# A change to a kernel

A Trainium2 kernel in Tile for eight cores. Each change is traced through the code before it is run; then its result is given, and at the end why.

## The inputs

From the reference program:

~~~python
D_MODEL = 1024
BATCH = 1
SEQ = 512
DEPTH = 1
MIX_WIDTH = D_MODEL
ATT_WIDTH = MIX_WIDTH // 2
ATT_HEAD_DIM = 64
ATT_HEADS = ATT_WIDTH // ATT_HEAD_DIM
ROT_DIM = ATT_HEAD_DIM // 4
ROPE_THETA = 500000.0
MOBA_BLOCK = 256
MOBA_TOPK = 3
Q_CHUNK = 128
MLSTM_WIDTH = MIX_WIDTH - ATT_WIDTH
MLSTM_HEADS = 4
MLSTM_HEAD_DIM = MLSTM_WIDTH // MLSTM_HEADS
MLSTM_CHUNK = 64
CONV_WIDTH = 4
NORM_EPS = 1e-6
IN_SPLITS = (ATT_WIDTH,) * 4 + (MLSTM_WIDTH,) * 5 + (MLSTM_HEADS,) * 2
kernel_name = 'hybrid_moba_mlstm_block'
_drawn_inputs = setup_float32
def setup_float32(seed: int = 0) -> dict:
    key = jax.random.key(0)
    ks = jax.random.split(key, 12)
    f32 = jnp.float32
    nrm = lambda k, shape: jax.random.normal(k, shape, f32)
    in_cols = sum(IN_SPLITS)
    return {
        'x': nrm(ks[0], (BATCH, SEQ, D_MODEL)),
        'pre_norm_g': 1.0 + 0.05 * nrm(ks[1], (DEPTH, D_MODEL)),
        'w_in': nrm(ks[2], (DEPTH, D_MODEL, in_cols)) * D_MODEL ** -0.5,
        'mlstm_i_bias': 0.1 * nrm(ks[3], (DEPTH, MLSTM_HEADS)),
        'mlstm_f_bias': jnp.linspace(3.0, 6.0, MLSTM_HEADS, dtype=f32)[None, :] + 0.01 * nrm(ks[4], (DEPTH, MLSTM_HEADS)),
        'conv_w': nrm(ks[5], (DEPTH, CONV_WIDTH, 2 * MLSTM_WIDTH)) * CONV_WIDTH ** -0.5,
        'conv_b': 0.01 * nrm(ks[6], (DEPTH, 2 * MLSTM_WIDTH)),
        'attn_out_g': 1.0 + 0.05 * nrm(ks[7], (DEPTH, ATT_WIDTH)),
        'mlstm_out_g': 1.0 + 0.05 * nrm(ks[8], (DEPTH, MLSTM_WIDTH)),
        'w_out': nrm(ks[9], (DEPTH, MIX_WIDTH, D_MODEL)) * MIX_WIDTH ** -0.5,
        'post_norm_g': 1.0 + 0.05 * nrm(ks[10], (DEPTH, D_MODEL)),
    }
def setup_float32(seed=0):
    import zlib
    import numpy as np
    out = dict(_drawn_inputs(seed))
    spreads = {}
    factors = {'mlstm_i_bias': 200.0, 'conv_b': 8.0, 'mlstm_out_g': 12.237, 'attn_out_g': 3.435}
    for name, (base, spread) in spreads.items():
        noise = np.random.default_rng([zlib.crc32(name.encode()), seed]).standard_normal(out[name].shape)
        drawn = base * np.exp(spread * noise) if base else spread * noise
        out[name] = jnp.asarray(drawn.astype(out[name].dtype))
    for name, factor in factors.items():
        out[name] = (out[name] * factor).astype(out[name].dtype)
    return out
def setup_inputs():
    return {k: jnp.asarray(v).astype(jnp.bfloat16) for k, v in setup_float32(0).items()}
~~~

## The kernel

This version passes the check below.

~~~python
import numpy as np
import concourse.bass as bass
from concourse import mybir
F32 = mybir.dt.float32
BF = mybir.dt.bfloat16
A = mybir.AluOpType
AF = mybir.ActivationFunctionType
X = mybir.AxisListType.X
EPS = 1e-6
BIG = 1e30
def input_shard_spec():
    return {}
def _rope_tables():
    import ml_dtypes
    half = 8
    inv = np.power(np.float32(500000.0), -np.arange(half, dtype=np.float32) * np.float32(2.0 / 16))
    ang = np.arange(512, dtype=np.float32)[:, None] * inv[None, :]
    cos, sin = np.cos(ang).T, np.sin(ang).T
    c = np.ones((128, 512), np.float32)
    s = np.zeros((128, 512), np.float32)
    r = np.zeros((128, 128), np.float32)
    for h in range(2):
        o = 64 * h
        c[o : o + 8] = cos
        c[o + 8 : o + 16] = cos
        s[o : o + 8] = sin
        s[o + 8 : o + 16] = sin
        for i in range(8):
            r[o + 8 + i, o + i] = -1.0
            r[o + i, o + 8 + i] = 1.0
    return np.concatenate([c, s, r], axis=1).astype(ml_dtypes.bfloat16)
def kernel(tc, ins, outs):
    with tc.manual_schedule():
        _body(tc, ins, outs)
def _body(tc, ins, outs):
    nc = tc.nc
    x = ins["x"][0]
    w_in = ins["w_in"][0]
    w_out = ins["w_out"][0]
    out = outs[0][0]
    g = nc.gpsimd
    V = nc.vector
    S = nc.scalar
    T = nc.tensor
    from contextlib import ExitStack
    with ExitStack() as es:
        P = es.enter_context(tc.sbuf_pool(name="main", bufs=1))
        PS = es.enter_context(tc.psum_pool(name="psum", bufs=1))
        def sb(shape, dt, name):
            return P.tile(shape, dt, name=name)
        def bank(i, shape, dt=F32):
            return PS.tile(shape, dt, name=f"b{i}")
        xt = sb([128, 4, 1024], BF, "xt")
        xv = x.rearrange("(t p) d -> p t d", p=128)
        wt = sb([128, 8, 770], BF, "wt")
        wv = w_in.rearrange("(k p) c -> p k c", p=128)
        rope = sb([128, 1152], BF, "rope")
        ropeD = nc.inline_tensor(_rope_tables(), name="rope_tab")
        wo = sb([128, 8, 1024], BF, "wo")
        prg = sb([8, 128], BF, "prg")
        prm = sb([12, 128], BF, "prm")
        pbias = sb([128, 2], BF, "pbias")
        pfg = sb([128, 8], F32, "pfg")
        pf = sb([128, 12], F32, "pf")
        gB = sb([128, 512], BF, "gB")
        xres = sb([128, 512], BF, "xres")
        nc.sync.dma_start(out=xt[:, 0, :], in_=xv[:, 0, :])
        nc.sync.dma_start(out=xt[:, 1, :], in_=xv[:, 1, :])
        nc.sync.dma_start(out=prg[:], in_=ins["pre_norm_g"][0].rearrange("(k p) -> k p", p=128))
        for t in range(2, 4):
            nc.sync.dma_start(out=xt[:, t, :], in_=xv[:, t, :])
        warm = sb([128, 512], BF, "warm")
        V.memset(warm[:], 0.0)
        onet = sb([128, 1], F32, "onet")
        epst = sb([128, 1], F32, "epst")
        tmp1 = sb([128, 1], F32, "tmp1")
        V.memset(onet[:], 1.0)
        V.memset(epst[:], EPS)
        S.activation(tmp1[:], onet[:], AF.Sqrt)
        idf = sb([128, 128], F32, "idf")
        idb = sb([128, 128], BF, "idb")
        onesf = sb([128, 128], F32, "onesf")
        g.memset(idf[:], 0.0)
        g.affine_select(out=idf[:], in_=idf[:], compare_op=A.not_equal, fill=1.0, base=0, pattern=[[-1, 128]], channel_multiplier=1)
        V.tensor_copy(idb[:], idf[:])
        g.memset(onesf[:], 1.0)
        pid = nc.partition_id()
        j4 = pid % 4
        base = pid * 128 + (pid // 4) * 1536
        def ldw(gi, pos):
            nc.sync.dma_start(out=wt[:, :, pos * 128 : pos * 128 + 128], in_=wv[:, :, bass.ds(base + 512 * gi, 128)])
        ldw(2, 4)
        with nc.allow_non_contiguous_dma(reason="gate columns"):
            nc.sync.dma_start(out=wt[:, :, 640:641], in_=wv[:, :, bass.ds(4608 + j4, 1)])
            nc.sync.dma_start(out=wt[:, :, 641:642], in_=wv[:, :, bass.ds(4612 + j4, 1)])
        ldw(1, 1)
        ldw(0, 0)
        nc.sync.dma_start(out=rope[:], in_=ropeD[:, :])
        nc.sync.dma_start(out=wt[:, :, 642:770], in_=wv[:, :, bass.ds(j4 * 128 + 1536, 128)])
        nc.sync.dma_start(out=wt[:, :, 384:512], in_=wv[:, :, bass.ds(j4 * 128 + 4096, 128)])
        nc.sync.dma_start(out=wt[:, :, 256:384], in_=wv[:, :, bass.ds(j4 * 128 + 3584, 128)])
        row = lambda ap, n: ap.rearrange("(o p) -> o p", o=n)
        c4 = bass.ds(j4 * 128, 128)
        cw = ins["conv_w"][0].rearrange("j (w c) -> (j w) c", w=2)
        g.dma_start(out=prm[2:10, :], in_=cw[:, c4])
        g.dma_start(out=prm[10:12, :], in_=row(ins["conv_b"][0], 2)[:, c4])
        with nc.allow_non_contiguous_dma(reason="small params"):
            g.dma_start(out=pbias[:, 0:1], in_=ins["mlstm_i_bias"][0, bass.ds(j4, 1)].partition_broadcast(128))
            g.dma_start(out=pbias[:, 1:2], in_=ins["mlstm_f_bias"][0, bass.ds(j4, 1)].partition_broadcast(128))
        g.dma_start(out=prm[0:1, :], in_=row(ins["attn_out_g"][0, c4], 1))
        g.dma_start(out=prm[1:2, :], in_=row(ins["mlstm_out_g"][0, c4], 1))
        wov = w_out.rearrange("(k p) c -> p k c", p=128)
        for q in range(4):
            nc.sync.dma_start(out=wo[:, 2 * q : 2 * q + 2, :], in_=wov[:, 2 * q : 2 * q + 2, :])
        for h in range(2):
            nc.sync.dma_start(out=gB[64 * h : 64 * h + 64, :], in_=ins["post_norm_g"][0, 512 * h : 512 * h + 512].partition_broadcast(64))
            nc.sync.dma_start(out=xres[64 * h : 64 * h + 64, :], in_=x[bass.ds(pid * 64, 64), 512 * h : 512 * h + 512])
        L = sb([128, 128], F32, "L")
        send = sb([128, 8, 130], BF, "send")
        recv = sb([128, 8, 130], BF, "recv")
        def dummies(wp, n):
            for _ in range(n):
                T.matmul(wp[:], warm[:, 0:128], warm[:], start=True, stop=True)
        hT = sb([128, 8, 512], BF, "hT")
        ssA = sb([128, 4], F32, "ssA")
        ssB = sb([128, 4], F32, "ssB")
        lnv = sb([128, 4], F32, "lnv")
        rstd = sb([128, 4], F32, "rstd")
        dgx = sb([128, 4, 128], BF, "dgx")
        junk = sb([128, 512], BF, "junk")
        junk2 = sb([128, 512], BF, "junk2")
        pgp = bank(4, [128, 8], BF)
        wp7 = bank(5, [128, 512])
        dummies(wp7, 6)
        T.transpose(pgp[:], prg[:], idb[0:8, 0:8])
        def stats(t):
            c = slice(t, t + 1)
            S.activation(junk[:], xt[:, t, 0:512], AF.Square, accum_out=ssA[:, c])
            V.tensor_tensor_reduce(junk2[:], xt[:, t, 512:1024], xt[:, t, 512:1024], 1.0 / 1024, EPS, A.mult, A.add, ssB[:, c])
        def root(t):
            c = slice(t, t + 1)
            S.activation(lnv[:, c], ssA[:, c], AF.Sqrt, scale=1.0 / 1024, bias=ssB[:, c])
        def scale(t):
            c = slice(t, t + 1)
            V.reciprocal(rstd[:, c], lnv[:, c])
            V.tensor_scalar(dgx[:, t, :], idb[:], rstd[:, c], None, A.mult)
        def transp(t, tp):
            for k in range(8):
                T.matmul(tp[k // 2][:, k % 2, (t % 2) * 128 : (t % 2) * 128 + 128], xt[:, t, k * 128 : k * 128 + 128], dgx[:, t, :], start=True, stop=True)
        def evac(hf, tp):
            def one(k, eng):
                o = hT[:, k, 256 * hf : 256 * hf + 256]
                i = tp[k // 2][:, k % 2, :]
                if eng is S:
                    S.activation(o, i, AF.Copy, scale=pfg[:, k : k + 1])
                else:
                    eng.tensor_scalar(o, i, pfg[:, k : k + 1], None, A.mult)
            def pair(q, eng):
                o = hT[:, 2 * q : 2 * q + 2, 256 * hf : 256 * hf + 256]
                eng.tensor_tensor(o, tp[q][:], pfg[:, 2 * q : 2 * q + 2].unsqueeze(2).to_broadcast([128, 2, 256]), A.mult)
            one(0, S)
            pair(1, V)
            one(1, S)
            one(4, S)
            pair(3, V)
            one(5, S)
        def projv(vp, hf, nv):
            for t2 in range(2):
                t = 2 * hf + t2
                for k in range(8):
                    T.matmul(vp[:, t2, 0:nv], hT[:, k, t * 128 : t * 128 + 128], wt[:, k, 512 : 512 + nv], start=k == 0, stop=k == 7)
        tp0 = [bank(q, [128, 2, 256]) for q in range(4)]
        stats(0)
        root(0)
        stats(1)
        scale(0)
        root(1)
        transp(0, tp0)
        dummies(wp7, 2)
        stats(2)
        scale(1)
        root(2)
        transp(1, tp0)
        dummies(wp7, 1)
        V.tensor_copy(pfg[:], pgp[:])
        stats(3)
        scale(2)
        root(3)
        scale(3)
        evac(0, tp0)
        tp1 = [bank(4 + q, [128, 2, 256]) for q in range(4)]
        transp(2, tp1)
        transp(3, tp1)
        pfp = bank(0, [128, 12], BF)
        T.transpose(pfp[:], prm[:], idb[0:12, 0:12])
        evac(1, tp1)
        V.tensor_copy(pf[:], pfp[:])
        korder = (0, 2, 3, 1, 4, 6, 7, 5)
        def proj_T(ps, c0, lo=0, hi=8):
            for n in range(lo, hi):
                k = korder[n]
                T.matmul(ps, wt[:, k, c0 : c0 + 128], hT[:, k, :], start=n == 0, stop=n == 7)
        def attn_arm():
            with tc.sbuf_pool(name="attn", bufs=1) as ap:
                N = lambda shape, dt, name: ap.tile(shape, dt, name=name)
                msk = N([128, 512], F32, "msk")
                g.memset(msk[:], 0.0)
                g.affine_select(out=msk[:, 384:512], in_=msk[:, 384:512], compare_op=A.is_ge, fill=-BIG, base=0, pattern=[[-1, 128]], channel_multiplier=1)
                gh = N([128, 1], F32, "gh")
                g.tensor_scalar(gh[:], pf[:, 0:1], 0.5, None, A.mult)
                qh = [N([128, 512], BF, f"qh{h}") for h in range(2)]
                for h in range(2):
                    g.memset(qh[h][64 * (1 - h) : 64 * (1 - h) + 64, :], 0.0)
                g.memset(send[:].bitcast(F32), 0.0)
                vS = N([128, 4, 2, 65], BF, "vS")
                g.memset(vS[:, :, :, 64:65], 1.0)
                gh2 = N([128, 1], F32, "gh2")
                g.tensor_scalar(gh2[:], pf[:, 1:2], 0.25, None, A.mult)
                S.activation(tmp1[:], onet[:], AF.Tanh)
                qb = [N([128, 512], BF, f"qb{w}") for w in range(2)]
                t1 = [N([128, 512], BF, f"t1{w}") for w in range(2)]
                t2 = [N([128, 512], BF, f"t2{w}") for w in range(2)]
                kr = N([128, 512], BF, "kr")
                kps = bank(0, [128, 512])
                proj_T(kps[:], 128)
                S.activation(qb[0][:], kps[:], AF.Copy)
                qps = bank(2, [128, 512])
                proj_T(qps[:], 0, 0, 4)
                rk = bank(1, [128, 512])
                T.matmul(rk[:], rope[:, 1024:1152], qb[0][:], start=True, stop=True)
                proj_T(qps[:], 0, 4, 8)
                S.activation(qb[1][:], qps[:], AF.Copy, scale=0.125)
                V.tensor_tensor(t1[0][:], qb[0][:], rope[:, 0:512], A.mult)
                V.tensor_tensor(t2[0][:], rk[:], rope[:, 512:1024], A.mult)
                V.tensor_tensor(kr[:], t1[0][:], t2[0][:], A.add)
                vp = bank(4, [128, 4, 128])
                projv(vp[:, 0:2, :], 0, 128)
                rq = bank(3, [128, 512])
                T.matmul(rq[:], rope[:, 1024:1152], qb[1][:], start=True, stop=True)
                projv(vp[:, 2:4, :], 1, 128)
                V.tensor_tensor(t1[1][:], qb[1][:], rope[:, 0:512], A.mult)
                V.tensor_tensor(t2[1][:], rq[:], rope[:, 512:1024], A.mult)
                for h in range(2):
                    sl = slice(64 * h, 64 * h + 64)
                    V.tensor_tensor(qh[h][sl, :], t1[1][sl, :], t2[1][sl, :], A.add)
                S.activation(vS[:, :, :, 0:64], vp[:].rearrange("p t (h d) -> p t h d", h=2), AF.Copy)
                thz, thm, tho = (N([128, 512], F32, n) for n in ("thz", "thm", "tho"))
                gz, zg = N([128, 512], F32, "gz"), N([128, 512], F32, "zg")
                azp, mzp, mop = bank(6, [128, 512]), bank(7, [128, 512]), None
                nm, rl = (N([128, 4, 2], F32, n) for n in ("nm", "rl"))
                O = N([128, 4, 128], BF, "O")
                ssq = N([128, 4], F32, "ssq")
                oj = N([128, 128], F32, "oj")
                ops = bank(5, [128, 3, 130])
                order = [(i, h) for i in (3, 2, 1, 0) for h in range(2)]
                ps_, pTs = {}, {}
                def score(n):
                    i, h = order[n]
                    w = 128 * (i + 1)
                    sps = bank(n % 3, [128, 512])
                    T.matmul(sps[:, 0:w], qh[h][:, i * 128 : i * 128 + 128], kr[:, 0:w], start=True, stop=True)
                    sm = N([128, 512], F32, f"sm{n % 3}")
                    V.tensor_tensor_reduce(sm[:, 0:w], sps[:, 0:w], msk[:, 512 - w : 512], -1.0, 3.0e38, A.add, A.min, nm[:, i, h : h + 1])
                    p = N([128, 512], BF, f"p{n % 3}")
                    S.activation(p[:, 0:w], sm[:, 0:w], AF.Exp, scale=-1.0, bias=nm[:, i, h : h + 1])
                    ps_[n] = p
                def trans(n):
                    i, h = order[n]
                    ptp = bank((3, 6)[n % 2], [128, 4, 128], BF)
                    p = ps_[n]
                    for jb in range(i + 1):
                        T.transpose(ptp[:, jb, :], p[:, jb * 128 : jb * 128 + 128], idb[:])
                    pT = N([128, 4, 128], BF, f"pT{n % 2}")
                    if n in (1, 3):
                        S.activation(pT[:, 0 : i + 1, :], ptp[:, 0 : i + 1, :], AF.Copy)
                    else:
                        V.tensor_copy(pT[:, 0 : i + 1, :], ptp[:, 0 : i + 1, :])
                    pTs[n] = pT
                def pv(n):
                    i, h = order[n]
                    o = ops[:, i % 3, :]
                    for jb in range(i + 1):
                        T.matmul(o[:, 65 * h : 65 * h + 65], pTs[n][:, jb, :], vS[:, jb, h, :], start=jb == 0, stop=jb == i)
                    if h == 1:
                        ov = o.rearrange("p (h d) -> p h d", h=2)
                        V.reciprocal(rl[:, i, :].unsqueeze(2), ov[:, :, 64:65])
                        V.tensor_tensor(
                            O[:, i, :].rearrange("p (h d) -> p h d", h=2), ov[:, :, 0:64], rl[:, i, :].unsqueeze(2).to_broadcast([128, 2, 64]), A.mult
                        )
                        S.activation(oj[:], O[:, i, :], AF.Square, accum_out=ssq[:, i : i + 1])
                for n in range(11):
                    if n < 8:
                        score(n)
                    if n in (0, 1):
                        proj_T(azp[:], 642, 4 * n, 4 * n + 4)
                    if n == 2:
                        S.activation(thz[:], azp[:], AF.Tanh, scale=0.5)
                        V.scalar_tensor_tensor(gz[:], thz[:], 1.0, azp[:], A.add, A.mult)
                    if n in (2, 3):
                        proj_T(mzp[:], 384, 4 * n - 8, 4 * n - 4)
                    if n in (4, 5):
                        if n == 4:
                            mop = bank(4, [128, 512])
                            S.activation(thm[:], mzp[:], AF.Tanh, scale=0.5)
                            V.scalar_tensor_tensor(zg[:], thm[:], 1.0, mzp[:], A.add, A.mult)
                        proj_T(mop[:], 256, 4 * n - 16, 4 * n - 12)
                    if n == 6:
                        S.activation(tho[:], mop[:], AF.Tanh, scale=0.5)
                        g.tensor_scalar(tho[:], tho[:], 1.0, gh2[:, 0:1], A.add, A.mult)
                        g.tensor_tensor(send[:, :, 64:128], tho[:].rearrange("p (d t) -> p d t", d=8), zg[:].rearrange("p (d t) -> p d t", d=8), A.mult)
                    if 2 <= n < 10:
                        trans(n - 2)
                    if n >= 3:
                        pv(n - 3)
                tps = bank(7, [128, 512], BF)
                for i in (3, 2, 1, 0):
                    T.transpose(tps[:, i * 128 : i * 128 + 128], O[:, i, :], idb[:])
                sv = send[:].rearrange("p (t h) f -> p t h f", h=2)
                for h in range(2):
                    sl = slice(64 * h, 64 * h + 64)
                    V.tensor_copy(sv[sl, :, h, 128:129], ssq[sl, :].unsqueeze(2))
                for h in range(2):
                    sl = slice(64 * h, 64 * h + 64)
                    V.tensor_tensor(sv[sl, :, h, 129:130], ssq[sl, :].unsqueeze(2), sv[sl, :, h, 128:129], A.subtract)
                V.scalar_tensor_tensor(
                    send[:, :, 0:64], tps[:].rearrange("p (d t) -> p d t", d=8), gh[:, 0:1], gz[:].rearrange("p (d t) -> p d t", d=8), A.mult, A.mult
                )
                dummies(bank(0, [128, 512]), 4)
        def mlstm_arm():
            with tc.sbuf_pool(name="ml", bufs=1) as ap:
                N = lambda shape, dt, name: ap.tile(shape, dt, name=name)
                U = N([128, 128], F32, "U")
                tri = N([128, 128], F32, "tri")
                zero = N([128, 1], F32, "zero")
                bias2 = N([128, 2], F32, "bias2")
                vS = N([128, 4, 129], BF, "vS")
                onesb = N([128, 512], BF, "onesb")
                ub, dg = {}, {}
                for pos in (1, 0):
                    ub[pos] = N([128, 515], BF, f"ub{pos}")
                    dg[pos] = N([128, 5, 128], BF, f"dg{pos}")
                g.tensor_copy(bias2[:], pbias[:])
                g.affine_select(out=U[:], in_=onesf[:], compare_op=A.is_ge, fill=0.0, base=0, pattern=[[1, 128]], channel_multiplier=-1)
                g.memset(zero[:], 0.0)
                g.memset(ub[1][:, 0:3], 0.0)
                g.memset(ub[0][:, 0:3], 0.0)
                g.memset(onesb[:], 1.0)
                g.memset(vS[:, :, 128:129], 1.0)
                def taps(pos):
                    g.tensor_tensor(
                        dg[pos][:], idf[:].unsqueeze(1).to_broadcast([128, 5, 128]), pf[:, 2 + pos : 12 : 2].unsqueeze(2).to_broadcast([128, 5, 128]), A.mult
                    )
                taps(1)
                g.memset(tri[:], BIG)
                g.affine_select(out=tri[:], in_=tri[:], compare_op=A.is_gt, fill=0.0, base=0, pattern=[[-1, 128]], channel_multiplier=1)
                taps(0)
                gp = N([128, 2, 4], F32, "gp")
                sp = N([128, 4], F32, "sp")
                vraw = N([128, 4, 128], F32, "vraw")
                vsum = N([128, 4], F32, "vsum")
                nvm = N([128, 4], F32, "nvm")
                S.activation(tmp1[:], onet[:], AF.Softplus)
                vps = []
                for b in range(2):
                    vps.append(bank(b, [128, 2, 130]))
                    projv(vps[b], b, 130)
                    V.tensor_tensor(
                        gp[:, :, 2 * b : 2 * b + 2], vps[b][:, :, 128:130].rearrange("p t w -> p w t"), bias2[:].unsqueeze(2).to_broadcast([128, 2, 2]), A.add
                    )
                S.activation(sp[:], gp[:, 1, :], AF.Softplus, scale=-1.0)
                S.activation(tmp1[:], onet[:], AF.Tanh)
                kps = bank(4, [128, 512])
                cum = N([128, 4], F32, "cum")
                V.tensor_tensor_scan(cum[:, 0:3], onesf[:, 0:3], sp[:, 0:3], 0.0, A.mult, A.add)
                for k in range(8):
                    if k == 4:
                        sm = bank(6, [128, 16])
                        T.matmul(sm[:, 0:4], U[:], sp[:], start=True, stop=False)
                        T.matmul(sm[:, 1:4], onesf[:], cum[:, 0:3], start=False, stop=True)
                    proj_T(kps[:], 128, k, k + 1)
                acol, Bc = N([128, 4], F32, "acol"), N([128, 4], F32, "Bc")
                V.tensor_tensor(acol[:], gp[:, 0, :], sm[:, 0:4], A.add)
                V.tensor_copy(Bc[:], sm[:, 0:4])
                for t in range(4):
                    S.activation(vraw[:, t, :], vps[t // 2][:, t % 2, 0:128], AF.Copy, accum_out=vsum[:, t : t + 1])
                g.tensor_scalar(nvm[:], vsum[:], -1.0 / 128, None, A.mult)
                g.tensor_tensor(vS[:, :, 0:128], vraw[:], nvm[:].unsqueeze(2).to_broadcast([128, 4, 128]), A.add)
                S.activation(ub[1][:, 3:515], kps[:], AF.Copy)
                aB = bank(7, [128, 512])
                for t in range(4):
                    T.matmul(aB[:, t * 128 : t * 128 + 128], acol[:, t : t + 1].to_broadcast([128, 128]), idf[:], start=True, stop=True)
                qps = bank(2, [128, 512])
                proj_T(qps[:], 0)
                Mr = N([128, 512], F32, "Mr")
                V.tensor_tensor_scan(Mr[:], aB[:], zero[:, 0:1].to_broadcast([128, 512]), 0.0, A.max, A.max)
                th, r, cps = {}, {}, {}
                for pos in (1, 0):
                    th[pos] = N([128, 512], F32, f"th{pos}")
                    r[pos] = N([128, 512], BF, f"r{pos}")
                def conv(pos):
                    cps[pos] = bank(3 + 2 * pos, [128, 512])
                    T.matmul(cps[pos][:], dg[pos][:, 4, :], onesb[:], start=True, stop=False)
                    for jj in range(4):
                        T.matmul(cps[pos][:], dg[pos][:, jj, :], ub[pos][:, jj : jj + 512], start=False, stop=jj == 3)
                def silu(pos):
                    V.scalar_tensor_tensor(r[pos][:], th[pos][:], 1.0, cps[pos][:], A.add, A.mult)
                MD = N([128, 4, 128], F32, "MD")
                E = N([128, 4, 640], F32, "E")
                mt, em = N([128, 4], F32, "mt"), N([128, 4], F32, "em")
                def off(j):
                    S.activation(E[:, j, 128 : 512 - 128 * j], Mr[:, (j + 1) * 128 :], AF.Exp, scale=-1.0, bias=acol[:, j : j + 1])
                off(0)
                for j in range(4):
                    V.scalar_tensor_tensor(MD[:, j, :], Mr[:, j * 128 : j * 128 + 128], acol[:, j : j + 1], tri[:], A.subtract, A.add)
                conv(1)
                S.activation(ub[0][:, 3:515], qps[:], AF.Copy)
                S.activation(E[:, :, 0:128], MD[:], AF.Exp, scale=-1.0)
                conv(0)
                off(1)
                S.activation(th[1][:], cps[1][:], AF.Tanh, scale=0.5)
                off(2)
                silu(1)
                S.activation(th[0][:], cps[0][:], AF.Tanh, scale=0.5)
                silu(0)
                sm2 = bank(6, [128, 16])
                for t in range(4):
                    T.matmul(sm2[:, t : t + 1], Mr[0:1, t * 128 : t * 128 + 128], onesf[0:1, 0:1], start=True, stop=True)
                V.tensor_tensor(mt[:], Bc[:], sm2[:, 0:4], A.subtract)
                S.activation(em[:], mt[:], AF.Exp)
                S.activation(tmp1[:], onet[:], AF.Sqrt)
                g.tensor_scalar(em[:], em[:], 1.0e18, None, A.min)
                kS, qS = r[1], r[0]
                wS = []
                sbk = {0: bank(5, [128, 512]), 1: bank(3, [128, 512]), 2: bank(7, [128, 512])}
                for j in range(4):
                    n = 512 - 128 * j
                    sps = sbk[1][:, 384:512] if j == 3 else sbk[j][:, 0:n]
                    T.matmul(sps, kS[:, j * 128 : j * 128 + 128], qS[:, j * 128 : 512], start=True, stop=True)
                    w = N([128, n], BF, f"w{j}")
                    V.scalar_tensor_tensor(w[:], sps, 0.25 * 128 ** -0.5, E[:, j, 0:n], A.mult, A.mult)
                    wS.append(w)
                dummies(bank(2, [128, 512]), 4)
                nps = [bank(b, [128, 2, 130]) for b in range(2)]
                for t in range(4):
                    for j in range(t + 1):
                        T.matmul(nps[t // 2][:, t % 2, 0:129], wS[j][:, (t - j) * 128 : (t - j) * 128 + 128], vS[:, j, :], start=j == 0, stop=j == t)
                wp0 = bank(7, [128, 512])
                dummies(wp0, 8)
                den, d2, vr, lv, c = (N([128, 4], F32, n) for n in ("den", "d2", "vr", "lv", "c"))
                nj = N([128, 128], F32, "nj")
                st = N([128, 2, 6], F32, "st")
                mv = N([128, 4, 2], F32, "mv")
                g.memset(send[:, :, 64:130], 0.0)
                for b in range(2):
                    S.activation(den[:, 2 * b : 2 * b + 2].unsqueeze(2), nps[b][:, :, 128:129], AF.Abs)
                    S.activation(nj[:], nps[b][:, 0, 0:128], AF.Square, scale=128.0 ** -0.5, accum_out=mv[:, 2 * b, 1:2])
                    V.bn_stats(st[:, b, :], nps[b][:, 1, 0:128])
                V.tensor_tensor(den[:], den[:], em[:], A.max)
                V.bn_aggr(mv[:, 1, :], st[:, 0, :])
                V.scalar_tensor_tensor(d2[:], den[:], EPS, den[:], A.mult, A.mult)
                V.bn_aggr(mv[:, 3, :], st[:, 1, :])
                V.tensor_tensor(vr[:], mv[:, :, 1], d2[:], A.add)
                S.activation(lv[:], vr[:], AF.Sqrt)
                V.reciprocal(c[:], lv[:])
                hm = N([128, 4, 128], BF, "hm")
                tps = bank(6, [128, 512], BF)
                for t in range(4):
                    src = nps[t // 2][:, t % 2, 0:128]
                    if t % 2 == 0:
                        S.activation(hm[:, t, :], src, AF.Copy, scale=c[:, t : t + 1])
                    else:
                        V.tensor_scalar(hm[:, t, :], src, c[:, t : t + 1], None, A.mult)
                    T.transpose(tps[:, t * 128 : t * 128 + 128], hm[:, t, :], idb[:])
                V.tensor_copy(send[:, 0:4, 0:64], tps[:, 0:256].rearrange("p (d t) -> p d t", d=4))
                S.activation(send[:, 4:8, 0:64], tps[:, 256:512].rearrange("p (d t) -> p d t", d=4), AF.Copy)
                dummies(bank(4, [128, 512]), 7)
        with tc.If(pid < 4) as cmp:
            attn_arm()
        with cmp.Else():
            mlstm_arm()
        g.memset(L[:], 0.0)
        for d in (-64, 0, 64):
            g.affine_select(out=L[:], in_=L[:], compare_op=A.not_equal, fill=1.0, base=d, pattern=[[-1, 128]], channel_multiplier=1)
        Lb = sb([128, 128], BF, "Lb")
        g.tensor_copy(Lb[:], L[:])
        with tc.collective(replica_groups=[list(range(8))], shared_outs=[recv[:]], sems=1) as cc:
            (rsem,) = cc.sems
            cc.remote_dma_broadcast_einops(recv[:], send[:], remote_sem=rsem, rearrange="R p S f -> S p R f")
            cc.wait_inc(rsem, 16, acquire=[recv[:]])
        S.activation(tmp1[:], onet[:], AF.Sqrt)
        ya = bank(0, [128, 512])
        ym = bank(1, [128, 512])
        sm = bank(2, [128, 8])
        sr = sb([128, 1], F32, "sr")
        ra, ra2 = sb([128, 1], F32, "ra"), sb([128, 1], F32, "ra2")
        yms, y, yg = sb([128, 512], F32, "yms"), sb([128, 512], F32, "y"), sb([128, 512], F32, "yg")
        def outp(ps, lhs, k0):
            for k in range(k0, k0 + 4):
                for h in range(2):
                    T.matmul(ps[64 * h : 64 * h + 64, :], lhs[:, k - k0, :], wo[:, k, 512 * h : 512 * h + 512], start=k == k0, stop=k == k0 + 3)
        hg = sb([128, 4, 64], BF, "hg")
        V.tensor_tensor(hg[:], recv[:, 4:8, 0:64], recv[:, 0:4, 64:128], A.mult)
        T.matmul(sm[:].rearrange("p (k f) -> p k f", k=4), Lb[:], recv[:, 0:4, 128:130], start=True, stop=True)
        outp(ya, recv[:, 0:4, 0:64], 0)
        V.reduce_sum(sr[:], sm[:], axis=X)
        outp(ym, hg, 4)
        S.activation(ra[:], sr[:], AF.Sqrt, scale=1.0 / 512, bias=epst[:, 0:1])
        V.reciprocal(ra2[:], ra[:])
        S.activation(yms[:], ya[:], AF.Copy, scale=ra2[:, 0:1])
        sy = sb([128, 2], F32, "sy")
        yj = sb([128, 512], F32, "yj")
        sm2 = bank(3, [128, 2])
        for h in range(2):
            sl = slice(256 * h, 256 * h + 256)
            V.tensor_tensor(y[:, sl], ym[:, sl], yms[:, sl], A.add)
            S.activation(yj[:, sl], y[:, sl], AF.Square, accum_out=sy[:, h : h + 1])
            T.matmul(sm2[:, 0:1], L[:], sy[:, h : h + 1], start=h == 0, stop=h == 1)
        V.tensor_tensor(yg[:], y[:], gB[:], A.mult)
        rb, rb2 = sb([128, 1], F32, "rb"), sb([128, 1], F32, "rb2")
        S.activation(rb[:], sm2[:, 0:1], AF.Sqrt, scale=1.0 / 1024, bias=epst[:, 0:1])
        V.reciprocal(rb2[:], rb[:])
        mine = sb([128, 512], BF, "mine")
        V.scalar_tensor_tensor(mine[:], yg[:], rb2[:, 0:1], xres[:], A.mult, A.add)
        every = sb([128, 8, 512], BF, "every")
        with tc.collective(replica_groups=[list(range(8))], shared_outs=[every[:]], sems=1) as cc:
            (rsem,) = cc.sems
            cc.remote_dma_broadcast_einops(every[:], mine[:], remote_sem=rsem, repeat="R p f -> S p R f")
            cc.wait_inc(rsem, 16, acquire=[every[:]])
        ov = out.rearrange("(r t) (h c) -> h t r c", r=8, h=2)
        for h in range(2):
            nc.sync.dma_start(out=ov[h], in_=every[64 * h : 64 * h + 64, :, :])
~~~

## The check

Each version is built for the chip and then run in the instruction-level simulator with its race detector on. The run must end, and the outputs must be finite and agree with the reference within bounds. A version can fail by a data race, a semaphore race, a deadlock, NaN or inf, wrong values, a read of memory that it has not written, or a refusal by the build. The simulator fills memory that was never written with NaN and refuses most reads of bytes that still belong to an earlier tile. Tile gives a tile its slot at its first write; tiles of one tag take their slots in the order in which the code first writes them, while other ready work may be reordered; a deadlock over slots is found when the kernel is built.

## Change 1, to the kernel above

~~~diff
--- before.py
+++ after.py
@@ -52,7 +52,7 @@
             return PS.tile(shape, dt, name=f"b{i}")
         xt = sb([128, 4, 1024], BF, "xt")
         xv = x.rearrange("(t p) d -> p t d", p=128)
-        wt = sb([128, 8, 770], BF, "wt")
+        wt = sb([128, 8, 642], BF, "wt")
         wv = w_in.rearrange("(k p) c -> p k c", p=128)
         rope = sb([128, 1152], BF, "rope")
         ropeD = nc.inline_tensor(_rope_tables(), name="rope_tab")
@@ -96,9 +96,8 @@
         ldw(1, 1)
         ldw(0, 0)
         nc.sync.dma_start(out=rope[:], in_=ropeD[:, :])
-        nc.sync.dma_start(out=wt[:, :, 642:770], in_=wv[:, :, bass.ds(j4 * 128 + 1536, 128)])
+        ldw(3, 2)
         nc.sync.dma_start(out=wt[:, :, 384:512], in_=wv[:, :, bass.ds(j4 * 128 + 4096, 128)])
-        nc.sync.dma_start(out=wt[:, :, 256:384], in_=wv[:, :, bass.ds(j4 * 128 + 3584, 128)])
         row = lambda ap, n: ap.rearrange("(o p) -> o p", o=n)
         c4 = bass.ds(j4 * 128, 128)
         cw = ins["conv_w"][0].rearrange("j (w c) -> (j w) c", w=2)
@@ -191,10 +190,11 @@
         tp1 = [bank(4 + q, [128, 2, 256]) for q in range(4)]
         transp(2, tp1)
         transp(3, tp1)
-        pfp = bank(0, [128, 12], BF)
-        T.transpose(pfp[:], prm[:], idb[0:12, 0:12])
         evac(1, tp1)
-        V.tensor_copy(pf[:], pfp[:])
+        def params(i):
+            pfp = bank(i, [128, 12], BF)
+            T.transpose(pfp[:], prm[:], idb[0:12, 0:12])
+            V.tensor_copy(pf[:], pfp[:])
         korder = (0, 2, 3, 1, 4, 6, 7, 5)
         def proj_T(ps, c0, lo=0, hi=8):
             for n in range(lo, hi):
@@ -207,15 +207,12 @@
                 g.memset(msk[:], 0.0)
                 g.affine_select(out=msk[:, 384:512], in_=msk[:, 384:512], compare_op=A.is_ge, fill=-BIG, base=0, pattern=[[-1, 128]], channel_multiplier=1)
                 gh = N([128, 1], F32, "gh")
-                g.tensor_scalar(gh[:], pf[:, 0:1], 0.5, None, A.mult)
                 qh = [N([128, 512], BF, f"qh{h}") for h in range(2)]
                 for h in range(2):
                     g.memset(qh[h][64 * (1 - h) : 64 * (1 - h) + 64, :], 0.0)
-                g.memset(send[:].bitcast(F32), 0.0)
+                g.memset(send[:, :, 128:130], 0.0)
                 vS = N([128, 4, 2, 65], BF, "vS")
                 g.memset(vS[:, :, :, 64:65], 1.0)
-                gh2 = N([128, 1], F32, "gh2")
-                g.tensor_scalar(gh2[:], pf[:, 1:2], 0.25, None, A.mult)
                 S.activation(tmp1[:], onet[:], AF.Tanh)
                 qb = [N([128, 512], BF, f"qb{w}") for w in range(2)]
                 t1 = [N([128, 512], BF, f"t1{w}") for w in range(2)]
@@ -234,32 +231,36 @@
                 V.tensor_tensor(t2[0][:], rk[:], rope[:, 512:1024], A.mult)
                 V.tensor_tensor(kr[:], t1[0][:], t2[0][:], A.add)
                 vp = bank(4, [128, 4, 128])
-                projv(vp[:, 0:2, :], 0, 128)
+                def vproj(lo, hi):
+                    for m in range(lo, hi):
+                        t, k = m // 8, m % 8
+                        T.matmul(vp[:, t, :], hT[:, k, t * 128 : t * 128 + 128], wt[:, k, 512:640], start=k == 0, stop=k == 7)
+                vproj(0, 10)
                 rq = bank(3, [128, 512])
                 T.matmul(rq[:], rope[:, 1024:1152], qb[1][:], start=True, stop=True)
-                projv(vp[:, 2:4, :], 1, 128)
+                vproj(10, 32)
+                params(6)
+                g.tensor_scalar(gh[:], pf[:, 0:1], 0.5, None, A.mult)
                 V.tensor_tensor(t1[1][:], qb[1][:], rope[:, 0:512], A.mult)
                 V.tensor_tensor(t2[1][:], rq[:], rope[:, 512:1024], A.mult)
                 for h in range(2):
                     sl = slice(64 * h, 64 * h + 64)
                     V.tensor_tensor(qh[h][sl, :], t1[1][sl, :], t2[1][sl, :], A.add)
                 S.activation(vS[:, :, :, 0:64], vp[:].rearrange("p t (h d) -> p t h d", h=2), AF.Copy)
-                thz, thm, tho = (N([128, 512], F32, n) for n in ("thz", "thm", "tho"))
-                gz, zg = N([128, 512], F32, "gz"), N([128, 512], F32, "zg")
-                azp, mzp, mop = bank(6, [128, 512]), bank(7, [128, 512]), None
+                thz, thm = (N([128, 512], F32, n) for n in ("thz", "thm"))
+                gz = N([128, 512], F32, "gz")
                 nm, rl = (N([128, 4, 2], F32, n) for n in ("nm", "rl"))
                 O = N([128, 4, 128], BF, "O")
                 ssq = N([128, 4], F32, "ssq")
                 oj = N([128, 128], F32, "oj")
-                ops = bank(5, [128, 3, 130])
                 order = [(i, h) for i in (3, 2, 1, 0) for h in range(2)]
-                ps_, pTs = {}, {}
+                ps_, pTs, ops, tps = {}, {}, {}, {}
                 def score(n):
                     i, h = order[n]
                     w = 128 * (i + 1)
-                    sps = bank(n % 3, [128, 512])
+                    sps = bank(n % 2, [128, 512])
                     T.matmul(sps[:, 0:w], qh[h][:, i * 128 : i * 128 + 128], kr[:, 0:w], start=True, stop=True)
-                    sm = N([128, 512], F32, f"sm{n % 3}")
+                    sm = N([128, 512], F32, f"sm{n % 2}")
                     V.tensor_tensor_reduce(sm[:, 0:w], sps[:, 0:w], msk[:, 512 - w : 512], -1.0, 3.0e38, A.add, A.min, nm[:, i, h : h + 1])
                     p = N([128, 512], BF, f"p{n % 3}")
                     S.activation(p[:, 0:w], sm[:, 0:w], AF.Exp, scale=-1.0, bias=nm[:, i, h : h + 1])
@@ -271,60 +272,90 @@
                     for jb in range(i + 1):
                         T.transpose(ptp[:, jb, :], p[:, jb * 128 : jb * 128 + 128], idb[:])
                     pT = N([128, 4, 128], BF, f"pT{n % 2}")
-                    if n in (1, 3):
+                    if n in (3,):
                         S.activation(pT[:, 0 : i + 1, :], ptp[:, 0 : i + 1, :], AF.Copy)
                     else:
                         V.tensor_copy(pT[:, 0 : i + 1, :], ptp[:, 0 : i + 1, :])
                     pTs[n] = pT
                 def pv(n):
                     i, h = order[n]
-                    o = ops[:, i % 3, :]
+                    if h == 0:
+                        ops[i] = bank((5, 2)[i % 2], [128, 130])
                     for jb in range(i + 1):
-                        T.matmul(o[:, 65 * h : 65 * h + 65], pTs[n][:, jb, :], vS[:, jb, h, :], start=jb == 0, stop=jb == i)
-                    if h == 1:
-                        ov = o.rearrange("p (h d) -> p h d", h=2)
-                        V.reciprocal(rl[:, i, :].unsqueeze(2), ov[:, :, 64:65])
-                        V.tensor_tensor(
-                            O[:, i, :].rearrange("p (h d) -> p h d", h=2), ov[:, :, 0:64], rl[:, i, :].unsqueeze(2).to_broadcast([128, 2, 64]), A.mult
-                        )
-                        S.activation(oj[:], O[:, i, :], AF.Square, accum_out=ssq[:, i : i + 1])
-                for n in range(11):
-                    if n < 8:
-                        score(n)
-                    if n in (0, 1):
-                        proj_T(azp[:], 642, 4 * n, 4 * n + 4)
-                    if n == 2:
-                        S.activation(thz[:], azp[:], AF.Tanh, scale=0.5)
-                        V.scalar_tensor_tensor(gz[:], thz[:], 1.0, azp[:], A.add, A.mult)
-                    if n in (2, 3):
-                        proj_T(mzp[:], 384, 4 * n - 8, 4 * n - 4)
-                    if n in (4, 5):
-                        if n == 4:
-                            mop = bank(4, [128, 512])
-                            S.activation(thm[:], mzp[:], AF.Tanh, scale=0.5)
-                            V.scalar_tensor_tensor(zg[:], thm[:], 1.0, mzp[:], A.add, A.mult)
-                        proj_T(mop[:], 256, 4 * n - 16, 4 * n - 12)
-                    if n == 6:
-                        S.activation(tho[:], mop[:], AF.Tanh, scale=0.5)
-                        g.tensor_scalar(tho[:], tho[:], 1.0, gh2[:, 0:1], A.add, A.mult)
-                        g.tensor_tensor(send[:, :, 64:128], tho[:].rearrange("p (d t) -> p d t", d=8), zg[:].rearrange("p (d t) -> p d t", d=8), A.mult)
-                    if 2 <= n < 10:
-                        trans(n - 2)
-                    if n >= 3:
-                        pv(n - 3)
-                tps = bank(7, [128, 512], BF)
-                for i in (3, 2, 1, 0):
-                    T.transpose(tps[:, i * 128 : i * 128 + 128], O[:, i, :], idb[:])
+                        T.matmul(ops[i][:, 65 * h : 65 * h + 65], pTs[n][:, jb, :], vS[:, jb, h, :], start=jb == 0, stop=jb == i)
+                def scaleO(i):
+                    ov = ops[i][:].rearrange("p (h d) -> p h d", h=2)
+                    V.reciprocal(rl[:, i, :].unsqueeze(2), ov[:, :, 64:65])
+                    V.tensor_tensor(
+                        O[:, i, :].rearrange("p (h d) -> p h d", h=2), ov[:, :, 0:64], rl[:, i, :].unsqueeze(2).to_broadcast([128, 2, 64]), A.mult
+                    )
+                    S.activation(oj[:], O[:, i, :], AF.Square, accum_out=ssq[:, i : i + 1])
+                def transO(i):
+                    if i % 2:
+                        tps[i // 2] = bank((4, 7)[i // 2], [128, 256], BF)
+                    T.transpose(tps[i // 2][:, (i % 2) * 128 : (i % 2) * 128 + 128], O[:, i, :], idb[:])
                 sv = send[:].rearrange("p (t h) f -> p t h f", h=2)
+                def finish(b):
+                    V.scalar_tensor_tensor(
+                        send[:, 4 * b : 4 * b + 4, 0:64],
+                        tps[b][:].rearrange("p (d t) -> p d t", d=4),
+                        gh[:, 0:1],
+                        gz[:, 256 * b : 256 * b + 256].rearrange("p (d t) -> p d t", d=4),
+                        A.mult,
+                        A.mult,
+                    )
+                score(0)
+                azp = bank(7, [128, 512])
+                proj_T(azp[:], 256, 0, 1)
+                score(1)
+                proj_T(azp[:], 256, 1, 8)
+                S.activation(thz[:], azp[:], AF.Tanh, scale=0.5)
+                score(2)
+                trans(0)
+                mzp = bank(4, [128, 512])
+                proj_T(mzp[:], 384, 0, 4)
+                score(3)
+                trans(1)
+                pv(0)
+                V.scalar_tensor_tensor(gz[:], thz[:], 1.0, azp[:], A.add, A.mult)
+                proj_T(mzp[:], 384, 4, 8)
+                score(4)
+                trans(2)
+                pv(1)
+                scaleO(3)
+                score(5)
+                trans(3)
+                pv(2)
+                S.activation(thm[:], mzp[:], AF.Tanh, scale=0.5)
+                transO(3)
+                score(6)
+                trans(4)
+                pv(3)
+                scaleO(2)
+                V.scalar_tensor_tensor(
+                    send[:, :, 64:128], thm[:].rearrange("p (d t) -> p d t", d=8), 1.0, mzp[:].rearrange("p (d t) -> p d t", d=8), A.add, A.mult
+                )
+                score(7)
+                trans(5)
+                pv(4)
+                transO(2)
+                trans(6)
+                pv(5)
+                scaleO(1)
+                trans(7)
+                pv(6)
+                transO(1)
+                finish(1)
+                pv(7)
+                scaleO(0)
+                transO(0)
                 for h in range(2):
                     sl = slice(64 * h, 64 * h + 64)
                     V.tensor_copy(sv[sl, :, h, 128:129], ssq[sl, :].unsqueeze(2))
                 for h in range(2):
                     sl = slice(64 * h, 64 * h + 64)
                     V.tensor_tensor(sv[sl, :, h, 129:130], ssq[sl, :].unsqueeze(2), sv[sl, :, h, 128:129], A.subtract)
-                V.scalar_tensor_tensor(
-                    send[:, :, 0:64], tps[:].rearrange("p (d t) -> p d t", d=8), gh[:, 0:1], gz[:].rearrange("p (d t) -> p d t", d=8), A.mult, A.mult
-                )
+                finish(0)
                 dummies(bank(0, [128, 512]), 4)
         def mlstm_arm():
             with tc.sbuf_pool(name="ml", bufs=1) as ap:
@@ -339,6 +370,7 @@
                 for pos in (1, 0):
                     ub[pos] = N([128, 515], BF, f"ub{pos}")
                     dg[pos] = N([128, 5, 128], BF, f"dg{pos}")
+                gh = N([128, 1], F32, "gh")
                 g.tensor_copy(bias2[:], pbias[:])
                 g.affine_select(out=U[:], in_=onesf[:], compare_op=A.is_ge, fill=0.0, base=0, pattern=[[1, 128]], channel_multiplier=-1)
                 g.memset(zero[:], 0.0)
@@ -350,20 +382,22 @@
                     g.tensor_tensor(
                         dg[pos][:], idf[:].unsqueeze(1).to_broadcast([128, 5, 128]), pf[:, 2 + pos : 12 : 2].unsqueeze(2).to_broadcast([128, 5, 128]), A.mult
                     )
-                taps(1)
-                g.memset(tri[:], BIG)
-                g.affine_select(out=tri[:], in_=tri[:], compare_op=A.is_gt, fill=0.0, base=0, pattern=[[-1, 128]], channel_multiplier=1)
-                taps(0)
                 gp = N([128, 2, 4], F32, "gp")
                 sp = N([128, 4], F32, "sp")
                 vraw = N([128, 4, 128], F32, "vraw")
                 vsum = N([128, 4], F32, "vsum")
                 nvm = N([128, 4], F32, "nvm")
                 S.activation(tmp1[:], onet[:], AF.Softplus)
-                vps = []
+                vps = [bank(b, [128, 2, 130]) for b in range(2)]
+                projv(vps[0], 0, 130)
+                params(3)
+                taps(1)
+                g.memset(tri[:], BIG)
+                g.affine_select(out=tri[:], in_=tri[:], compare_op=A.is_gt, fill=0.0, base=0, pattern=[[-1, 128]], channel_multiplier=1)
+                taps(0)
+                g.tensor_scalar(gh[:], pf[:, 1:2], 0.25, None, A.mult)
+                projv(vps[1], 1, 130)
                 for b in range(2):
-                    vps.append(bank(b, [128, 2, 130]))
-                    projv(vps[b], b, 130)
                     V.tensor_tensor(
                         gp[:, :, 2 * b : 2 * b + 2], vps[b][:, :, 128:130].rearrange("p t w -> p w t"), bias2[:].unsqueeze(2).to_broadcast([128, 2, 2]), A.add
                     )
@@ -422,57 +456,67 @@
                 silu(1)
                 S.activation(th[0][:], cps[0][:], AF.Tanh, scale=0.5)
                 silu(0)
+                ogp = bank(4, [128, 512])
+                proj_T(ogp[:], 256, 0, 5)
+                tho, G = N([128, 512], F32, "tho"), N([128, 512], F32, "G")
+                kS, qS = r[1], r[0]
+                wS = []
+                sbk = [bank(b, [128, 512]) for b in (5, 2, 7, 3)]
+                for j in range(4):
+                    n = 512 - 128 * j
+                    sps = sbk[j][:, 0:n]
+                    T.matmul(sps, kS[:, j * 128 : j * 128 + 128], qS[:, j * 128 : 512], start=True, stop=True)
+                    w = N([128, n], BF, f"w{j}")
+                    V.scalar_tensor_tensor(w[:], sps, 0.25 * 128 ** -0.5, E[:, j, 0:n], A.mult, A.mult)
+                    wS.append(w)
                 sm2 = bank(6, [128, 16])
                 for t in range(4):
                     T.matmul(sm2[:, t : t + 1], Mr[0:1, t * 128 : t * 128 + 128], onesf[0:1, 0:1], start=True, stop=True)
                 V.tensor_tensor(mt[:], Bc[:], sm2[:, 0:4], A.subtract)
-                S.activation(em[:], mt[:], AF.Exp)
-                S.activation(tmp1[:], onet[:], AF.Sqrt)
-                g.tensor_scalar(em[:], em[:], 1.0e18, None, A.min)
-                kS, qS = r[1], r[0]
-                wS = []
-                sbk = {0: bank(5, [128, 512]), 1: bank(3, [128, 512]), 2: bank(7, [128, 512])}
-                for j in range(4):
-                    n = 512 - 128 * j
-                    sps = sbk[1][:, 384:512] if j == 3 else sbk[j][:, 0:n]
-                    T.matmul(sps, kS[:, j * 128 : j * 128 + 128], qS[:, j * 128 : 512], start=True, stop=True)
-                    w = N([128, n], BF, f"w{j}")
-                    V.scalar_tensor_tensor(w[:], sps, 0.25 * 128 ** -0.5, E[:, j, 0:n], A.mult, A.mult)
-                    wS.append(w)
-                dummies(bank(2, [128, 512]), 4)
-                nps = [bank(b, [128, 2, 130]) for b in range(2)]
+                S.activation(em[:], mt[:], AF.Exp, scale=2.0)
+                g.tensor_scalar(em[:], em[:], 1.0e36, EPS, A.min, A.mult)
+                proj_T(ogp[:], 256, 5, 8)
+                S.activation(tho[:], ogp[:], AF.Tanh, scale=0.5)
+                g.tensor_scalar(G[:], tho[:], 1.0, gh[:, 0:1], A.add, A.mult)
+                mh = N([128, 1], F32, "mh")
+                g.memset(mh[:], -0.5)
+                g.memset(send[:, :, 64:130], 0.0)
+                nps = [bank(b, [128, 130]) for b in (0, 1, 6, 5)]
                 for t in range(4):
                     for j in range(t + 1):
-                        T.matmul(nps[t // 2][:, t % 2, 0:129], wS[j][:, (t - j) * 128 : (t - j) * 128 + 128], vS[:, j, :], start=j == 0, stop=j == t)
-                wp0 = bank(7, [128, 512])
-                dummies(wp0, 8)
-                den, d2, vr, lv, c = (N([128, 4], F32, n) for n in ("den", "d2", "vr", "lv", "c"))
+                        T.matmul(nps[t][:, 0:129], wS[j][:, (t - j) * 128 : (t - j) * 128 + 128], vS[:, j, :], start=j == 0, stop=j == t)
+                wp0 = bank(3, [128, 512])
+                dummies(wp0, 6)
+                nq, d2, vr, c = (N([128, 4], F32, n) for n in ("nq", "d2", "vr", "c"))
                 nj = N([128, 128], F32, "nj")
                 st = N([128, 2, 6], F32, "st")
                 mv = N([128, 4, 2], F32, "mv")
-                g.memset(send[:, :, 64:130], 0.0)
+                for t in (0, 2):
+                    S.activation(nq[:, t : t + 1], nps[t][:, 128:129], AF.Copy)
+                    S.activation(nj[:], nps[t][:, 0:128], AF.Square, scale=128.0 ** -0.5, accum_out=mv[:, t, 1:2])
+                for b, t in enumerate((1, 3)):
+                    V.bn_stats(st[:, b, :], nps[t][:, 0:128])
+                    V.tensor_copy(nq[:, t : t + 1], nps[t][:, 128:129])
+                    V.bn_aggr(mv[:, t, :], st[:, b, :])
+                V.tensor_tensor(d2[:], nq[:], nq[:], A.mult)
+                V.scalar_tensor_tensor(d2[:], d2[:], EPS, em[:], A.mult, A.max)
+                V.tensor_tensor(vr[:], mv[:, :, 1], d2[:], A.add)
+                g.tensor_tensor(c[:], vr[:], mh[:].to_broadcast([128, 4]), A.pow)
+                hm = N([128, 4, 128], BF, "hm")
+                tps = [bank(b, [128, 256], BF) for b in (2, 7)]
+                for t in range(4):
+                    if t % 2 == 0:
+                        S.activation(hm[:, t, :], nps[t][:, 0:128], AF.Copy, scale=c[:, t : t + 1])
+                    else:
+                        V.tensor_scalar(hm[:, t, :], nps[t][:, 0:128], c[:, t : t + 1], None, A.mult)
+                    T.transpose(tps[t // 2][:, (t % 2) * 128 : (t % 2) * 128 + 128], hm[:, t, :], idb[:])
                 for b in range(2):
-                    S.activation(den[:, 2 * b : 2 * b + 2].unsqueeze(2), nps[b][:, :, 128:129], AF.Abs)
-                    S.activation(nj[:], nps[b][:, 0, 0:128], AF.Square, scale=128.0 ** -0.5, accum_out=mv[:, 2 * b, 1:2])
-                    V.bn_stats(st[:, b, :], nps[b][:, 1, 0:128])
-                V.tensor_tensor(den[:], den[:], em[:], A.max)
-                V.bn_aggr(mv[:, 1, :], st[:, 0, :])
-                V.scalar_tensor_tensor(d2[:], den[:], EPS, den[:], A.mult, A.mult)
-                V.bn_aggr(mv[:, 3, :], st[:, 1, :])
-                V.tensor_tensor(vr[:], mv[:, :, 1], d2[:], A.add)
-                S.activation(lv[:], vr[:], AF.Sqrt)
-                V.reciprocal(c[:], lv[:])
-                hm = N([128, 4, 128], BF, "hm")
-                tps = bank(6, [128, 512], BF)
-                for t in range(4):
-                    src = nps[t // 2][:, t % 2, 0:128]
-                    if t % 2 == 0:
-                        S.activation(hm[:, t, :], src, AF.Copy, scale=c[:, t : t + 1])
-                    else:
-                        V.tensor_scalar(hm[:, t, :], src, c[:, t : t + 1], None, A.mult)
-                    T.transpose(tps[:, t * 128 : t * 128 + 128], hm[:, t, :], idb[:])
-                V.tensor_copy(send[:, 0:4, 0:64], tps[:, 0:256].rearrange("p (d t) -> p d t", d=4))
-                S.activation(send[:, 4:8, 0:64], tps[:, 256:512].rearrange("p (d t) -> p d t", d=4), AF.Copy)
+                    V.tensor_tensor(
+                        send[:, 4 * b : 4 * b + 4, 0:64],
+                        tps[b][:].rearrange("p (d t) -> p d t", d=4),
+                        G[:, 256 * b : 256 * b + 256].rearrange("p (d t) -> p d t", d=4),
+                        A.mult,
+                    )
                 dummies(bank(4, [128, 512]), 7)
         with tc.If(pid < 4) as cmp:
             attn_arm()
~~~

### Trace

1. Hunks in order.
- `wt` shrinks from 770 to 642 columns. `ldw(3, 2)` fills 256:384; the loads of 642:770 and of column 3584 go.
- The `prm` transpose and the `pf` copy move into `params(i)`, called in each arm: bank 6 (attention), bank 3 (mLSTM).
- Attention: `gh` moves later, `gh2`, `tho`, `zg` and `mop` go, the `send` memset narrows to 128:130, and `vproj` splits 10/22.
- Attention loop: unrolled; scores on banks 0/1, `sm` two tags, `ops` on 2/5, `tps` on 4/7, `finish` by halves.
- mLSTM: `gh`, `params(3)` and later `taps`; new `ogp`, `tho`, `G`; `em` squared; `nps` on four banks; `pow` on GpSimd; gated `send`.

2. Does `ldw(3, 2)` fetch the right columns? `base = pid*128 + (pid//4)*1536`, plus 1536. Core 2 gives 256+1536 = 1792, the old `j4*128+1536`. Core 6 gives 768+1536+1536 = 3840, the old `j4*128+3584` with j4 = 2. Attention now reads its z gate at 256 and mLSTM its o gate at 256. Gates stay at 640:642 and `projv(..., 130)` ends at 642. Every remaining column has a writer and lies in range.

3. Does the moved gating keep the product? Before, attention sent `(tho+1)*0.25*g*(thm+1)*mz` in 64:128. Now it sends `(thm+1)*mz`, and mLSTM sends `hm*(tho+1)*0.25*g`. `hg` multiplies the two, so the algebra holds. The gain is `pf[:, 1:2]` per channel; after the transpose channels are on partitions, so `G` matches `tps`. `ogp` is also channel by token.

4. Is all of `send` written in attention, with the whole memset gone? `finish(1)` and `finish(0)` cover d 4..7 and 0..3 of 0:64; the product covers 64:128 for all d; the memset covers 128:130, before the half-partition `ssq` writes. In mLSTM, 64:130 is memset and 0:64 is written for b = 0, 1. Nothing is left unwritten.

5. Who writes `pf` before each reader? In attention `params(6)` precedes `gh`, whose first use is `finish(1)`. In mLSTM `params(3)` precedes `taps(1)`, `taps(0)` and `gh`. `prm` comes from loads issued before the arms. `evac` uses `pfg`, not `pf`. Both arms write `pf` for themselves, so no arm depends on the other.

6. Attention banks: is any old tile touched after its successor's first write?
- Bank 6: `tp1[2]`, then `pfp`, then odd `ptp`; each is evacuated first.
- Bank 2: `qps` is read into `qb[1]`, then `ops[3]` at `pv(0)`, then `ops[1]` at `pv(4)`, after `scaleO(3)`.
- Bank 5: `tp1[1]`, `ops[2]` at `pv(2)`, `ops[0]` at `pv(6)`, after `scaleO(2)`.
- Bank 7: `azp` is last read by `gz`, before `transO(3)`.
- Bank 4: `vp`, then `mzp`, last read by the product before `score(7)`; `transO(1)` opens `tps[0]` later.
No lifetime crosses.

7. SBUF tags in the unrolled order. `p{n%3}`: `score(3)` writes p0 after `trans(0)`; `score(5)` p2 after `trans(2)`; `score(7)` p1 after `trans(4)`. `pT{n%2}`: `trans(2)` follows `pv(0)`, `trans(5)` follows `pv(3)`, `trans(7)` follows `pv(5)`. `sm{n%2}` is consumed by the Exp in the same call. Closed without a cycle.

8. Accumulation split by other matmuls: `vproj(0, 10)` stops at t=1, k=1, then `rq` goes to bank 3, then k=2 continues in bank 4. The Trainium skill's PSUM page says a `first_mm` clears bits of its own bank only. So `rq` cannot disturb the open group, and t=0 had finished before t=1 began. `azp` (bank 7) is split around `score(1)` on bank 1, `mzp` (bank 4) around banks 1, 6 and 2, and `ogp` (bank 4) around 5, 2, 7, 3 and 6. All are other banks.

9. mLSTM banks.
- 3: `pfp`, `cps[0]`, `sbk[3]`, `wp0`. 5: `cps[1]`, `sbk[0]`, `nps[3]`.
- 2: `qps`, `sbk[1]`, `tps[0]`. 7: `aB`, `sbk[2]`, `tps[1]`.
- 6: `sm`, `sm2`, `nps[2]`. 4: `kps`, `ogp`, final dummies.
- 0 and 1: `vps`, read by `gp` and `vraw`, then `nps[0]`, `nps[1]`.
`silu` reads `cps` before `sbk`; the four `w` reads precede `nps`; `mt` reads `sm2` before `nps[2]`; `tho` reads `ogp` before the dummies. `vps[1]` first writes bank 1 after `params(3)`, with no conflict. In each chain the last reader comes first.

10. Could engine queues wait in a ring? TensorE's transpose in `params(3)` needs `prm`; VectorE's copy needs that; GpSimd's `taps` need the copy. VectorE's `gp` adds need `bias2`, issued earlier on GpSimd. At the end `c` needs `vr`, the `hm` scalings need `c`, and the transposes need `hm`. The chain is acyclic.

11. Numbers. Formerly d2 = EPS*max(|n|, min(exp(mt), 1e18))². Now max(EPS*n², EPS*min(exp(2mt), 1e36)), which is equal. Can exp(2mt) overflow? Head 0 forgets about 0.07 per token, near 38 after 512, and `Mr` is at least 0 and follows i plus that sum, so mt is at most about 38 and usually far less; 2mt = 76 stays below 88. Underflow to 0 leaves the n² and variance terms. `vr` at -0.5 equals the old reciprocal of the root.

12. Operands. `mv[:, t, 1:2]` gets accumulators at t = 0, 2 and `bn_aggr` at t = 1, 3, so `mv[:, :, 1]` is full. The GpSimd operations read `vr`, `mh`, `tho`, `em`, all SBUF. The new VectorE products take one PSUM input each. `A.pow` in a GpSimd `tensor_tensor` is the one unfamiliar instruction; the Trainium skill does not say whether it is accepted, and no printed line refuses it.

13. Space: `wt` loses 2 KiB; mLSTM adds `tho` and `G` at 2 KiB each plus small columns. Growth is about 2 KiB, with large tiles totalling far below the limit.

14. Nothing found fails on any schedule. The riskiest new access is `tps[0]` on bank 4 over `mzp`, closed by the product into `send[:, :, 64:128]`, issued before `score(7)` and so before `transO(1)`. The residual doubt is acceptance of `pow`. The forecast is a pass.

Verdict before the run: it passes the check (chance of passing: 86 in 100).

### Result

The version passed the check.

## Why change 1 passed

A near version deadlocked:

~~~text
concourse.bass_interp.DeadlockException: Deadlock detected!
Tile b4_461 (needed by I-462, InstMatmult from kernel.py::296) is waiting for a slot of tag 'b4' (without tag= or offset=, a tile's tag is its name) of pool 'psum' (bufs=1); all of that tag's slots are held by b4_397.
If the tiles on a line above must be live at the same time, raise bufs= for their tag or give some of them another tag.
Core 0, ins I-464, InstMatmult from kernel.py::262 deadlocked waiting for instruction I-462, InstMatmult from kernel.py::296 to start in instruction I-464
[cut]
~~~

From that version to this one:

~~~diff
--- before.py
+++ after.py
@@ -293,5 +293,5 @@
                 def transO(i):
                     if i % 2:
-                        tps[i // 2] = bank((7, 4)[i // 2], [128, 256], BF)
+                        tps[i // 2] = bank((4, 7)[i // 2], [128, 256], BF)
                     T.transpose(tps[i // 2][:, (i % 2) * 128 : (i % 2) * 128 + 128], O[:, i, :], idb[:])
                 sv = send[:].rearrange("p (t h) f -> p t h f", h=2)
~~~

The change is most fragile on bank 4. `mzp` lives there from `proj_T(mzp[:], 384, 0, 4)` until its last reader, the VectorE product into `send[:, :, 64:128]`, which stands after `score(6)` and `scaleO(2)`. `transO(3)` stands earlier, before `score(6)`.

In this version `(4, 7)[i // 2]` gives `transO(3)` bank 7 (3 // 2 = 1). Its old tile `azp` was last read by the `gz` line, before `score(4)`. Bank 4 is reopened only at `transO(1)`, after the product.

The near version's `(7, 4)[i // 2]` gave `transO(3)` bank 4. The message says `b4_461`, needed by I-462, waits for the slot held by `b4_397`. By the diff's numbering line 296 is the transpose in `transO`, so these are `tps[1]` and `mzp`, the tile before it on bank 4. I-464, from line 262, is the matmul of `score(6)`, which TensorE issues next, and it waits behind I-462. VectorE's reduce in `score(6)` needs that matmul and precedes the product that would free `mzp`, so the ring closes.

The deciding rule is in the code and the message: the `psum` pool has `bufs=1` and each bank is one tag, so a new tile's first write needs the old tile's last reader, and, since `tc.manual_schedule()` makes each engine issue its instructions in the order written, that reader must not depend on work queued behind the write.

The trace in hindsight. The forecast was right. Step 6 decided it: it puts the `gz` read of `azp` before `transO(3)` on bank 7, and the product's read of `mzp` before `transO(1)` on bank 4. Step 14 names that bank 4 reuse as the riskiest access and cites the product, the line whose place decides the near version. 

Step 12 left GpSimd's acceptance of `A.pow` open; the result settles it for the build and the simulator, while a chip run is not run. Step 11 rests on an estimated forget sum, "near 38", not on printed values, and step 13 forms no full total; the pass shows neither broke this check. Step 10 tested mLSTM queues only, so the attention ring was closed by step 6 alone.

To carry over. When PSUM tiles are reassigned among single-slot bank tags in an unrolled loop, evaluate each bank index by hand and check that the old tile's last reader does not depend on work queued behind the new tile's first write.
